# A change to a kernel

A Trainium2 kernel in Tile. Each change is traced through the code before it is run; then its result is given, and at the end why.

## The inputs

From the reference program:

~~~python
D_MODEL = 1024
BATCH = 1
SEQ = 512
DEPTH = 1
M_HEADS = 4
M_HEAD_DIM = D_MODEL // (2 * M_HEADS)
M_CHUNK = 64
CONV_W = 4
A_HEADS = 8
A_KV_GROUPS = 2
A_HPG = A_HEADS // A_KV_GROUPS
A_HEAD_DIM = D_MODEL // (2 * A_HEADS)
CMP_BLOCK = 32
CMP_STRIDE = 16
SEL_BLOCK = 64
SEL_TOP_N = 16
WINDOW = 512
Q_BLOCK = 128
FORCED_BONUS = 1e3
NUM_BUCKETS = 32
MAX_DISTANCE = 128
N_EXPERTS = 32
TOP_K = 4
D_EXPERT = D_MODEL
SWIGLU_LIMIT = 7.0
SWIGLU_ALPHA = 1.702
EXPERT_ROWS = 128
EPS = 1e-6
D_MIX = M_HEADS * M_HEAD_DIM + A_HEADS * A_HEAD_DIM
SPLIT_SIZES = (
    M_HEADS * M_HEAD_DIM,
    M_HEADS * M_HEAD_DIM,
    M_HEADS * M_HEAD_DIM,
    M_HEADS * M_HEAD_DIM,
    M_HEADS,
    M_HEADS,
    A_HEADS * A_HEAD_DIM,
    A_KV_GROUPS * A_HEAD_DIM,
    A_KV_GROUPS * A_HEAD_DIM,
    A_KV_GROUPS * A_HEAD_DIM,
    A_KV_GROUPS * A_HEAD_DIM,
    A_KV_GROUPS * A_HEAD_DIM,
    A_KV_GROUPS * A_HEAD_DIM,
    A_HEADS * 3,
)
D_IN = sum(SPLIT_SIZES)
def setup_inputs(seed: int = 0) -> dict:
    key = jax.random.key(seed)
    ks = jax.random.split(key, 24)
    nrm = lambda k, shape, s: jax.random.normal(k, shape, jnp.float32) * s
    L = DEPTH
    gate_base = jnp.concatenate([jnp.zeros((M_HEADS,), jnp.float32),
                                 jnp.linspace(3.0, 6.0, M_HEADS, dtype=jnp.float32)])
    return {
        "x": nrm(ks[0], (BATCH, SEQ, D_MODEL), 1.0),
        "c": nrm(ks[1], (BATCH, D_MODEL), 1.0),
        "w_ada": nrm(ks[2], (L, D_MODEL, 6 * D_MODEL), 0.5 * D_MODEL ** -0.5),
        "b_ada": nrm(ks[3], (L, 6 * D_MODEL), 0.02),
        "g_pre_mix": 1.0 + nrm(ks[4], (L, D_MODEL), 0.05),
        "g_post_mix": 1.0 + nrm(ks[5], (L, D_MODEL), 0.05),
        "g_pre_ffn": 1.0 + nrm(ks[6], (L, D_MODEL), 0.05),
        "g_post_ffn": 1.0 + nrm(ks[7], (L, D_MODEL), 0.05),
        "w_in": nrm(ks[8], (L, D_MODEL, D_IN), D_MODEL ** -0.5),
        "b_gates": gate_base + nrm(ks[9], (L, 2 * M_HEADS), 0.1),
        "conv_qk": nrm(ks[10], (L, CONV_W, 2 * M_HEADS * M_HEAD_DIM), CONV_W ** -0.5),
        "w_cmp_k": nrm(ks[11], (L, CMP_BLOCK, A_HEAD_DIM, A_HEAD_DIM), (CMP_BLOCK * A_HEAD_DIM) ** -0.5),
        "w_cmp_v": nrm(ks[12], (L, CMP_BLOCK, A_HEAD_DIM, A_HEAD_DIM), (CMP_BLOCK * A_HEAD_DIM) ** -0.5),
        "pos_cmp_k": nrm(ks[13], (L, CMP_BLOCK, A_HEAD_DIM), 0.1),
        "pos_cmp_v": nrm(ks[14], (L, CMP_BLOCK, A_HEAD_DIM), 0.1),
        "rel_bias": nrm(ks[15], (NUM_BUCKETS, A_HEADS), 0.5),
        "w_out": nrm(ks[16], (L, D_MIX, D_MODEL), D_MIX ** -0.5),
        "w_router": nrm(ks[17], (L, D_MODEL, N_EXPERTS), D_MODEL ** -0.5),
        "b_router": nrm(ks[18], (L, N_EXPERTS), 0.01),
        "w_up": nrm(ks[19], (L, N_EXPERTS, D_MODEL, 2 * D_EXPERT), D_MODEL ** -0.5),
        "b_up": nrm(ks[20], (L, N_EXPERTS, 2 * D_EXPERT), 0.01),
        "w_down": nrm(ks[21], (L, N_EXPERTS, D_EXPERT, D_MODEL), D_EXPERT ** -0.5),
        "b_down": nrm(ks[22], (L, N_EXPERTS, D_MODEL), 0.01),
    }
def setup_inputs(seed=0):
    import zlib
    import numpy as np
    out = dict(_drawn_inputs(seed))
    spreads = {}
    factors = {'g_post_ffn': 4.154, 'pos_cmp_k': 8.0, 'b_router': 3.367, 'b_up': 8.0, 'b_down': 8.0}
    for name, (base, spread) in spreads.items():
        noise = np.random.default_rng([zlib.crc32(name.encode()), seed]).standard_normal(out[name].shape)
        drawn = base * np.exp(spread * noise) if base else spread * noise
        out[name] = __import__('jax').numpy.asarray(drawn.astype(out[name].dtype))
    for name, factor in factors.items():
        out[name] = (out[name] * factor).astype(out[name].dtype)
    return out
~~~

## The kernel

This version passes the check below. Parts that the changes do not touch are left out, as marked.

~~~python
import math
from contextlib import ExitStack
import numpy as np
import concourse.bass as bass
import concourse.tile as tile
from concourse import mybir
F32 = mybir.dt.float32
F32R = mybir.dt.float32r
BF16 = mybir.dt.bfloat16
I32 = mybir.dt.int32
U32 = mybir.dt.uint32
AF = mybir.ActivationFunctionType
OP = mybir.AluOpType
AX = mybir.AxisListType
PSUM = bass.MemoryType.PSUM
DRAM = bass.MemoryType.DRAM
S = 512
D = 1024
NQ = 4
KT = 8
E = 32
NEG = -1e30
OOB = 1 << 14
# ... lines 24 to 35 stand in the diff
    for kd in KINDS:
        steps.append((SLOTS[kd], len(caps)))
        caps += SLOTS[kd]
    by = [*range(E0), *sorted(range(E0, E), key=lambda x: -caps[x])]
    assert len(caps) == E and KINDS.count("X") == 1 and KINDS[-1] == "S"
    return steps, [by.index(x) for x in range(E)], [caps[x] for x in by]
C_ID, C_IO, C_E, C_R, C_P0, C_J, C_KY, C_KP, C_K = 0, 128, 256, 288, 320, 321, 325, 357, 358
C_TI, C_TS, C_NM, C_VR, C_N = 0, 128, 256, 384, 385
def _const_main():
# ... lines 45 to 54 left out
    key = np.where(np.arange(32) < E0, 2.0 ** (22 - np.arange(32)), -np.arange(32))
# ... lines 56 to 73 left out
def mm3(nc, out, lh, ll, rh, rl, start, stop):
    nc.tensor.matmul(out, lhsT=lh, rhs=rh, start=start, stop=False)
    nc.tensor.matmul(out, lhsT=lh, rhs=rl, start=False, stop=False)
    nc.tensor.matmul(out, lhsT=ll, rhs=rh, start=False, stop=stop)
class K:
    def __init__(self, tc, A, dbg=None):
        self.tc, self.nc, self.A, self.dbg = tc, tc.nc, A, dbg or {}
# ... lines 81 to 90 stand in the diff
        self.last = self.nc.sync.dma_start(dst, src)
def emit(tc, A, dbg=None, stop_at=99):
    nc = tc.nc
    k = K(tc, A, dbg)
    es = ExitStack()
    cpool = es.enter_context(tc.tile_pool(name="const", bufs=1))
    dram = es.enter_context(tc.tile_pool(name="dram", bufs=1, space=DRAM))
    wpool = es.enter_context(tc.tile_pool(name="wts", bufs=5, side="right"))
    pk = ExitStack()
    kpool = pk.enter_context(tc.tile_pool(name="kw", bufs=1, side="right"))
    p1 = ExitStack()
    ps = p1.enter_context(tc.tile_pool(name="ps", bufs=2, space=PSUM))
    k.sp = p1.enter_context(tc.tile_pool(name="small", bufs=1))
    keep = p1.enter_context(tc.tile_pool(name="keep", bufs=8))
    mp = p1.enter_context(tc.tile_pool(name="mp", bufs=3))
    yp = p1.enter_context(tc.tile_pool(name="yp", bufs=9))
    pb = ExitStack()
    b2 = pb.enter_context(tc.tile_pool(name="b2", bufs=1))
    BUFS = {"r": NR, "P0": 8, "r2": 8, "hx": NX, "yt": 9, "L": 6, "P": 8}
    nb = [0]
    def t2(name, dt=F32, shape=(128, 512), tag="r"):
        nb[0] += 1
        pool = (kpool if tag in ("L", "P", "r2") else keep if tag == "P0" else yp if tag == "yt" else
                opool if tag in ("scr", "scr2", "h2", "hT2") else b2)
        return pool.tile(list(shape), dt, name=f"{name}_{nb[0]}", tag=tag, bufs=BUFS[tag])
    def pst(name, tag="z", shape=(128, 512)):
        nb[0] += 1
        return ps.tile(list(shape), F32, name=f"{name}_{nb[0]}", tag=tag)
# ... lines 119 to 124 left out
    ident = cst[:, C_ID:C_ID + 128]
# ... lines 126 to 150 left out
        pz = pst("bias", "s")
# ... lines 152 to 159 left out
        for kk in range(KT):
# ... lines 161 to 170 left out
        src = pb.rearrange("p (b j r) -> p j b r", b=4, j=4)[:, :, :, 0]
        dst = modT[:, part * 16:(part + 1) * 16].rearrange("p (j b) -> p j b", j=4)
        bias = prmT[:, R_BADA + part * 16:R_BADA + (part + 1) * 16].rearrange("p (j b) -> p j b", j=4)
        nc.vector.tensor_tensor(dst, src, bias, op=OP.add)
# ... lines 175 to 180 left out
        for _ in range(2):
# ... lines 182 to 198 left out
        nc.scalar.activation(r, t, AF.Exp, scale=-0.5)
# ... lines 200 to 219 left out
    for kk in range(KT):
        pz = pst("xT", "t")
# ... lines 222 to 227 left out
    def wchunk(name, segs, nk=KT, pools=None, after=None):
        W = sum(b - a for a, b in segs)
        res = []
        for k0 in range(0, KT, nk):
            pr_, ph_, pl_ = pools[k0 // nk] if pools else (wpool,) * 3
            raw = pr_.tile([128, nk, W], F32, name=f"{name}r{k0}", tag="w")
# ... lines 234 to 238 left out
            hi = ph_.tile([128, nk, W], F32R, name=f"{name}h{k0}", tag="w")
            lo = pl_.tile([128, nk, W], F32R, name=f"{name}l{k0}", tag="w")
# ... lines 241 to 252 left out
    for kk in range(KT):
# ... lines 254 to 262 left out
    y4 = dram.tile([S * 4, D], F32, name="y4")
# ... lines 264 to 283 left out
        pz = pst("zn", tag)
        sl = slice(q * 128, (q + 1) * 128)
        for kk in range(KT):
# ... lines 287 to 292 left out
        pz = pst("zt", "z")
        sl = slice(cb * 128, (cb + 1) * 128)
        for kk in range(KT):
# ... lines 296 to 298 left out
    def vm_of(w, half, after=None):
        res = []
# ... lines 301 to 313 left out
    nc.gpsimd.dma_start(bg, bass.AP(tensor=A["b_gates"].tensor, offset=A["b_gates"].offset, ap=[[0, 128], [1, 8]]))
# ... lines 315 to 325 left out
    nc.scalar.activation(lf, lf, AF.Exp, scale=-1.0)
# ... lines 327 to 353 left out
    def m_max():
        pu, pgr = pst("pu", "t"), pst("pgr", "t")
# ... lines 356 to 361 left out
        st = 1
# ... lines 363 to 368 left out
        cm = ur[cur]
# ... lines 370 to 416 left out
    def m_head(h):
# ... lines 418 to 442 left out
        for b in range(NQ):
# ... lines 444 to 450 left out
            dn = k.sp.tile([128, 2], F32, name=f"dn{h}{b}", tag="dn", bufs=4)
# ... lines 452 to 464 left out
        for nm, src in (("k", A["pos_cmp_k"]), ("v", A["pos_cmp_v"])):
# ... lines 466 to 474 left out
    def cmp_kv():
        wc = {}
        for nm, src in (("k", A["w_cmp_k"]), ("v", A["w_cmp_v"])):
            wc[nm] = mp.tile([128, 2, 8, 64], F32, name="wc" + nm, tag="w")
# ... lines 479 to 481 left out
        for j, nm in enumerate(("k", "v")):
# ... lines 483 to 582 left out
    def a_branch(h, g, br, tag):
# ... lines 584 to 586 left out
        for q in range(NQ):
# ... lines 588 to 592 left out
            nc.vector.tensor_tensor_reduce(out=Ls[q], in0=pS[:, :N], in1=big[h][:, 384 - 128 * q:384 - 128 * q + N],
                                           scale=-1.0, scalar=3e38, op0=OP.add, op1=OP.min,
# ... lines 595 to 612 left out
    def a_head(h):
# ... lines 614 to 616 left out
        first = True
        for br in range(2):
            for kt in range(NQ):
                for x in range(2):
                    nc.tensor.matmul(pY[:, kt * 128:512], lhsT=V[kt][:, br, g].rearrange("p a d -> p (a d)"),
                                     rhs=PT[br][TILE[kt]][x][:, cols(kt, kt, NQ)], start=first, stop=False)
                    first = False
# ... lines 624 to 635 left out
    def yw(kps):
        for kp in kps:
            raw, hi, lo = (wpool.tile([128, 2, D], dt, name=f"wo{n}{kp}", tag="w")
# ... lines 639 to 643 left out
    def ysp(kk, tag="hx"):
# ... lines 645 to 648 left out
    def y_mm(q, j, kks, tag):
        py = pst("y", tag)
        sl = slice(q * 128, (q + 1) * 128)
        sj = slice(j * 512, (j + 1) * 512)
        for kk in kks:
# ... lines 654 to 709 left out
    nc.gpsimd.dma_start(br_, bass.AP(tensor=A["b_router"].tensor, offset=A["b_router"].offset, ap=[[0, 128], [1, 32]]))
# ... lines 711 to 726 left out
    for kk in range(4):
# ... lines 728 to 735 left out
    for kk in range(4, 7):
# ... lines 737 to 742 left out
    pz = pst("crow", "z")
    for kk in range(KT):
# ... lines 745 to 762 left out
    h2d = dram.tile([S, D], F32, name="h2d")
# ... lines 764 to 766 left out
    def y_sum(q, kks):
        for j in range(2):
            y = P0[q, j]
            py = y_mm(q, j, kks, "sz"[j])
# ... lines 771 to 773 left out
    def norm(i, qs):
        s_ = k.sp.tile([128, len(qs)], F32, name=f"ss{i}{qs[0]}")
# ... lines 776 to 781 left out
    def x_mid(q):
        pl = plg[q // 2][:, q % 2 * 32:q % 2 * 32 + 32]
        for j in range(2):
            xs = xm[q][:, j * 512:(j + 1) * 512]
# ... lines 786 to 814 left out
    rt = es.enter_context(tc.tile_pool(name="rt", bufs=1, side="right"))
    w2pool = es.enter_context(tc.tile_pool(name="w2", bufs=NW - 5, side="right"))
    raws = []
    def rawtile(shape):
        p_ = w2pool if 0 < len(raws) % NW <= NW - 5 else wpool
        raws.append(p_.tile(shape, F32, name=f"raw{len(raws)}", tag="w"))
        return raws[-1]
    def up_w(src, kk, q=nc.sync):
        raw = rawtile([128, 2048])
        q.dma_start(raw, src[kk * 128:(kk + 1) * 128, :])
        return raw
    ahead = [up_w(A["w_up"][0, n // KT], n % KT) for n in range(NW - 1)]
    xg0 = rt.tile([128, D], F32, name="xg0")
# ... lines 828 to 843 left out
    def route(qs):
# ... lines 845 to 856 left out
        last = nc.vector.tensor_reduce(mb[:, sl], eoh[:, 0], op=OP.max, axis=AX.X)
        nc.vector.tensor_tensor(eoh[:, 1].rearrange("p n e j -> p (n e) j"), eoh[:, 0].rearrange("p n e j -> p (n e) j"),
                                cst[:, C_J:C_J + 4][:, None, :].to_broadcast([128, n * 32, 4]), op=OP.mult)
        nc.vector.tensor_reduce(tab[:, sl, 2], eoh[:, 1], op=OP.max, axis=AX.X)
        return last
# ... lines 862 to 869 left out
    for qs in ((0, 1), (2, 3)):
        last = route(qs)
        with tc.issue_after(last.ins):
# ... lines 873 to 875 left out
    if stop_at <= 4:
        po_.close(); p1.close(); es.close(); return
# ... lines 878 to 886 left out
                            op=OP.mult)
    nc.vector.tensor_copy(cnt, pp_[:, 128:160])
    nc.vector.tensor_tensor(g4, v8[:, :, 0:4], v8[:, :, 0:1].to_broadcast([128, NQ, 4]), op=OP.subtract)
    nc.scalar.activation(g4, g4, AF.Exp)
    nc.vector.tensor_reduce(gs4, g4, op=OP.add, axis=AX.X)
    nc.vector.reciprocal(gs4, gs4)
    nc.vector.tensor_tensor(g4, g4, gs4[:, :, None].to_broadcast([128, NQ, 4]), op=OP.mult)
# ... lines 894 to 900 stand in the diff
    sel = ep.tile([64, 2, 32], F32R, name="sel")
    for i in range(2):
        o = slice(32 * i, 32 * i + 32)
        nc.vector.tensor_copy(sel[o, 0], cst[o, C_ID + 32 * i:C_ID + 32 * i + 32])
# ... lines 905 to 911 stand in the diff
        for c, tg, src in ((0, "y", up_[:, 0:1024]), (1024, "l", up_[:, 1024:2048]), (2048, "y", dn_)):
            raw = ep.tile([64, 1024], F32, name=f"braw{c}", tag=tg)
            for r in (0, 32):
                nc.gpsimd.dma_start(raw[r:r + 32], src)
            if c == 1024:
                nc.gpsimd.tensor_scalar(raw, raw, 1.0, 1.0, op0=OP.add, op1=OP.mult)
            o = bt[0:64, c:c + 1024]
            nc.scalar.activation(o, raw, AF.Copy)
            nc.gpsimd.tensor_tensor(o[32:64], raw[32:64], o[32:64].bitcast(F32), op=OP.subtract)
    def indices(sets, tag):
        n = len(sets)
        pz = pq.tile([128, n, 4], F32, name=f"slot{tag}", tag="t")
        for i, parts in enumerate(sets):
            ohb = rt.tile([128, NQ, 128], BF16, name=f"oh{tag}{i}", tag="ohb", bufs=2)
            for pos_, vals, a, b in parts:
                nc.vector.tensor_tensor(ohb[:, :, a:b], cst[:, C_IO:C_IO + b - a][:, None, :].to_broadcast([128, NQ, b - a]),
                                        pos_[:, :, None].to_broadcast([128, NQ, b - a]), op=OP.is_equal)
                for q in range(NQ):
                    nc.tensor.matmul(pz[a:b, i, 0:3], lhsT=ohb[:, q, a:b], rhs=vals[:, q], start=(q == 0), stop=(q == 3))
        sv = rt.tile([128, n, 3], F32, name="sv" + tag, tag="sv", bufs=2)
        nc.vector.tensor_copy(sv, pz[:, :, 0:3])
        ti = rt.tile([128, n], I32, name="ti" + tag, tag="ti", bufs=3)
        di = rt.tile([128, n], I32, name="di" + tag, tag="di", bufs=3)
        nc.vector.scalar_tensor_tensor(ti, sv[:, :, 0], float(OOB), sv[:, :, 1], op0=OP.add, op1=OP.add)
        last = nc.vector.scalar_tensor_tensor(di, ti, 4.0, sv[:, :, 2], op0=OP.mult, op1=OP.add)
        return ti, di, last
    def half_w(src, c, k2):
        raw = rawtile([128, 2, 2, 512])
        for r in range(2):
            k.load(raw[:, r], src[(2 * k2 + r) * 128:(2 * k2 + r + 1) * 128, :].rearrange(
                "p (h c n) -> p h c n", h=2, c=2)[:, :, c, :])
        return raw
    def dn_w(src, c):
# ... lines 945 to 976 stand in the diff
    def mm_w(outs, xT, kk, ws, first, j=None, last=False):
        if j is not None:
            x = xT[0][:, kk, 128 * j:128 * j + 128]
            for c in range(2):
                for o, w in zip(outs, ws):
                    nc.tensor.matmul(o, lhsT=x, rhs=w[c], start=first and c == 0, stop=last and c == 1)
            return
        xh, xl = xT[0][:, kk, 0:128], xT[0][:, kk, 128:256]
        for o, (wh, wl) in zip(outs, ws):
            nc.tensor.matmul(o, lhsT=xh, rhs=wh, start=first, stop=False)
        for o, (wh, wl) in zip(outs, ws):
            nc.tensor.matmul(o, lhsT=xl, rhs=wh, start=False, stop=False)
        for o, (wh, wl) in zip(outs, ws):
            nc.tensor.matmul(o, lhsT=xh, rhs=wl, start=False, stop=False)
    def mm_b(outs, sel_, c0):
# ... lines 992 to 1024 stand in the diff
        nc.vector.scalar_tensor_tensor(l, pg_, 7.0, l, op0=OP.min, op1=OP.mult)
    def act_end(l, sg):
        nc.vector.scalar_tensor_tensor(l, sg, SG7, l, op0=OP.min, op1=OP.mult)
# ... lines 1028 to 1114 stand in the diff
        nc.gpsimd.tensor_copy(byx[:, :, 0], posm)
        nc.gpsimd.tensor_copy(byx[:, :, 1], tab[:, :, 2])
        bxT = bx[0:64, 256:768]
        key = ep.tile([128, 2, 32], F32, name="key")
        one = ep.tile([128, 2], F32, name="keycol")
        pz = ptile("byx", "t")
        for h in range(4):
# ... lines 1122 to 1128 left out
        rank = one[:, 1:2]
        nc.vector.tensor_reduce(rank, key[:, 1], op=OP.add, axis=AX.X)
        nc.vector.tensor_scalar(sel[:, 1], cst[0:64, C_R:C_R + 32], rank[0:64], None, op0=OP.is_equal)
        perm = ep.tile([64, 2, 32], F32, name="perm")
        nc.gpsimd.memset(perm, 0.0)
        for i in range(2):
            o = slice(32 * i, 32 * i + 32)
            nc.vector.tensor_copy(perm[o, i], sel[o, 1].bitcast(F32))
        for q in range(NQ):
            nc.tensor.transpose(pz[0:64, 1, q * 128:(q + 1) * 128], byx[:, q].rearrange("p a e -> p (a e)"), ident)
        nc.scalar.activation(bxT, pz[0:64, 1], AF.Copy)
        yield
        nc.tensor.matmul(pz[:, 0, 32:64], lhsT=cst[0:32, C_P0:C_P0 + 1].to_broadcast([32, 128]), rhs=perm[0:32, 0],
                         start=True, stop=True)
        xi = ep.tile([1, 64], I32, name="xi")
        nc.vector.tensor_copy(xi[:, 0:32], pz[0:1, 0, 32:64])
# ... lines 1145 to 1148 left out
        pos2 = rt.tile([128, NQ, 33], F32, name="pos2")
        tab2 = rt.tile([128, NQ, 3, 32], BF16, name="tab2")
# ... lines 1151 to 1159 left out
    def more(rank, xi):
# ... lines 1161 to 1172 left out
        pz = pq.tile([128, 512], F32, name="capr", tag="t")
# ... lines 1174 to 1183 left out
        for st in (1, 2, 4, 8, 16):
# ... lines 1185 to 1198 left out
        nc.vector.tensor_reduce(xt_[:, 3:4], xb[:, 1], op=OP.add, axis=AX.X)
        nc.vector.tensor_tensor(xt_[:, 1:2], xt_[:, 1:2], xt_[:, 3:4], op=OP.add)
        nc.vector.tensor_copy(xt_[:, 2:3], pend[:, 31:32])
        xrow = ep.tile([128, 2, XB], F32, name="xrow")
        for c in range(2):
            pz = pq.tile([128, 512], F32, name=f"xrow{c}", tag="t")
            nc.tensor.transpose(pz[:, 0:128], xt_[:, c:c + 1].to_broadcast([128, 128]), ident)
            nc.vector.tensor_copy(xrow[:, c], pz[:, 0:XB])
        nc.vector.tensor_copy(xi[:, 32:32 + XB], xrow[0:1, 0])
        nc.vector.tensor_copy(xi[:, 60:61], xt_[0:1, 2:3])
        nc.vector.tensor_scalar(xi[:, 61:62], xt_[0:1, 2:3], 1.0, None, op0=OP.min)
        selx = ep.tile([128, XB], F32, name="selx")
        k32 = ep.tile([128, 1], F32, name="k32")
        for i in range(4):
            o = slice(32 * i, 32 * i + 32)
            nc.vector.tensor_scalar(k32[o], cst[o, C_P0:C_P0 + 1], -32.0 * i, None, op0=OP.add)
        nc.vector.tensor_scalar(selx, xrow[:, 0], k32, None, op0=OP.is_equal)
        return selx, xrow
    def wsrc(e, dyn):
        if not dyn:
            return A["w_up"][0, e], A["w_down"][0, e]
        return tuple(A[n][0, bass.ds(e, 1)].rearrange("a d f -> (a d) f") for n in ("w_up", "w_down"))
    def prep(some):
        sets, own = [], []
        for i in some:
            kd, e = steps[i]
            p_, t_ = (posm, tab) if i < E0 else tb[2:]
            if len(kd) > 1:
                new = [[(p_[:, :, e + h], t_[:, :, :, e + h], sum(kd[:h]), sum(kd[:h + 1])) for h in range(len(kd))]]
            else:
                new = [[(p_[:, :, x], t_[:, :, :, e], 0, 128)] for x in ((e, 32) if kd[0] > 128 else (e,))]
            sets += new
            own += [i] * len(new)
        ti, di, last = indices(sets, f"s{some[0]}")
# ... lines 1233 to 1321 stand in the diff
                nc.tensor.transpose(pz[:, 0, b * 128:(b + 1) * 128],
                                    colp[:, 2, 4 * j + b:4 * j + b + 1].to_broadcast([128, 128]), ident)
            nc.scalar.activation(g[:, j * 512:(j + 1) * 512], pz[:, 0], AF.Copy)
        return g
    def partial(q, y, more=False):
        yv = y4[q * 512:(q + 1) * 512, :].rearrange("(p j) d -> p j d", j=4)
        yl = []
        for i in range(2):
            t = rawtile([128, 2, D])
# ... lines 1331 to 1335 left out
            yl.append(t)
        for j in range(4):
            if j == 0 and not more:
                nc.scalar.activation(y, yl[0][:, 0], AF.Copy, scale=g4[:, q, 0:1])
# ... lines 1340 to 1342 left out
    def ytile(i):
        if i % 2 == 0:
            nb[0] += 1
            yqs[:] = [ep.tile([128, 2, D], F32, name=f"yq{nb[0]}", tag=f"t{ysl[i // 2]}")]
        return yqs[0][:, i % 2]
    def finish(q, y, nm):
        ssf = ep.tile([128, 1], F32, name=f"ssf{nm}{q}", tag="ssf", bufs=2)
        scr = ep.tile([128, D], F32, name=f"scrf{nm}{q}", tag="y")
        nc.scalar.activation(scr, y, AF.Square, accum_out=ssf)
        nc.gpsimd.tensor_tensor(y, y, gp2, op=OP.mult)
        r = rstd_of(ssf, D, f"rf{nm}{q}")
        nc.vector.scalar_tensor_tensor(y, y, r, xm[q], op0=OP.mult, op1=OP.add)
        k.load(A["out"][0, q * 128:(q + 1) * 128, :], y)
    ti, di = idx[len(steps) - 1][0]
    tf = ep.tile([128, 1 + NQ], F32, name="tf")
    nc.vector.tensor_scalar(tf[:, 0:1], ti, 1.0, None, op0=OP.add)
    nc.vector.tensor_scalar(tf[:, 1:], cst[:, C_J:C_J + 4], -128.0, tf[:, 0:1], op0=OP.mult, op1=OP.add)
    oht = ep.tile([128, NQ, 128], F32R, name="oht", tag="y")
    nc.vector.tensor_tensor(oht, cst[:, C_IO:C_IO + 128][:, None, :].to_broadcast([128, NQ, 128]),
                            tf[:, 1:, None].to_broadcast([128, NQ, 128]), op=OP.is_equal)
    gl = ep.tile([128, NQ, 5], F32, name="gl")
    nc.vector.tensor_tensor(gl[:, :, 0:4], cst[:, C_J:C_J + 4][:, None, :].to_broadcast([128, NQ, 4]),
                            tab2[:, :, 2, E - 1:E].to_broadcast([128, NQ, 4]), op=OP.is_equal)
    nc.vector.tensor_tensor(gl[:, :, 0:4], gl[:, :, 0:4], g4, op=OP.mult)
    nc.vector.tensor_reduce(gl[:, :, 4], gl[:, :, 0:4], op=OP.add, axis=AX.X)
# ... lines 1368 to 1375 stand in the diff
        partial(q, yq[q])
    yh, yl_ = (ep.tile([128, D], F32R, name=f"yr{t}", tag=t) for t in ("l", "sg"))
    k.split(yh, yl_, py)
    for q in range(NQ):
        pc = ptile("comb", ("uA", "uB", "t", "uA")[q])
        for n in range(2):
            for i, w in enumerate((yh, yl_)):
# ... lines 1383 to 1386 left out
        else:
            nc.scalar.activation(yq[q], pc, AF.Copy, scale=gl[:, q, 4:5])
# ... lines 1389 to 1392 left out
    ys = etile("y")
    nc.scalar.activation(ys, py, AF.Copy)
    scatter(ys, di)
    free[:] = [0, 1, 2]
    ysl = [0, 1]
    nm_ = nc.values_load(xi[0:1, 61:62], min_val=0, max_val=1, skip_runtime_bounds_check_because=why)
    with tc.For_i(0, nm_, 1):
        nx = nc.values_load(xi[0:1, 60:61], min_val=0, max_val=XB, skip_runtime_bounds_check_because=why)
        with tc.For_i(0, nx, 1) as i:
            ev = nc.values_load(xi[0:1, bass.ds(i + 32, 1)], min_val=0, max_val=31, skip_runtime_bounds_check_because=why)
            selc = ep.tile([128, 1], F32R, name="selc")
            nc.vector.tensor_copy(selc, selx[:, bass.ds(i, 1)])
            px = ep.tile([128, NQ], F32, name="px")
            bx = ep.tile([128, 1], F32, name="bx")
            nc.vector.tensor_copy(bx, xrow[:, 1, bass.ds(i, 1)])
            nc.vector.tensor_scalar(px, posm[:, :, bass.ds(ev, 1)].rearrange("p q a -> p (q a)"), bx, None,
                                    op0=OP.subtract)
            tx = ep.tile([128, NQ, 3], BF16, name="tx")
# ... lines 1411 to 1427 stand in the diff
            finish(q, yq[q], "2")
    es.close()
_INS = ['x', 'w_ada', 'w_in', 'b_gates', 'w_cmp_k', 'w_cmp_v', 'pos_cmp_k', 'pos_cmp_v', 'rel_bias', 'w_out', 'w_router',
        'b_router', 'w_up', 'b_up', 'w_down', 'b_down']
_PRM = ['b_ada', 'g_pre_mix', 'g_post_mix', 'g_pre_ffn', 'g_post_ffn', 'c', 'conv_qk']
def _stage(inputs):
    prm = np.concatenate([np.asarray(inputs[n]).reshape(-1, 128) for n in _PRM])
    return {"cst": _const_main(), "oh": _const_bucket(), "prm": prm}
def kernel(**inputs):
# ... lines 1437 to 1441 left out
    for n, a in named:
        arrays[f"in_{n}_dram"] = a
        A[n] = nc.dram_tensor(f"in_{n}_dram", a.shape, mybir.dt.from_np(a.dtype), kind="ExternalInput").ap()
    A["out"] = nc.dram_tensor("out_0_dram", (1, S, D), F32, kind="ExternalOutput").ap()
# ... lines 1446 to 1449 left out
~~~

## The check

Each version is built for the chip and then run in the instruction-level simulator with its race detector on. The run must end, and the outputs must be finite and agree with the reference within bounds. A version can fail by a data race, a semaphore race, a deadlock, NaN or inf, wrong values, a read of memory that it has not written, or a refusal by the build. The simulator fills memory that was never written with NaN and refuses most reads of bytes that still belong to an earlier tile. Tile gives a tile its slot at its first write; tiles of one tag take their slots in the order in which the code first writes them, while other ready work may be reordered; a deadlock over slots is found when the kernel is built.

## Change 1, to the kernel above

~~~diff
--- before.py
+++ after.py
@@ -24,12 +24,12 @@
 NR = 14
 NX = 16
 NK = 4
-NW = 9
-NH = 4
-NL = 2
+NW = 8
+NS = 4
+GP = 512
 SG7 = 1.0 / (1.0 + math.exp(-1.702 * 7.0))
-SLOTS = {"S": (128,), "X": (256,), "H": (64, 64)}
-KINDS = "SSHHXHSSHSSHSSSHSSSHSSHS"
+SLOTS = {"S": (128,), "X": (192,), "H": (64, 64)}
+KINDS = "SSHSSHSSHSXSHSSHSSHSHSHS"
 E0 = 2
 def _steps():
     steps, caps = [], []
@@ -81,10 +81,13 @@
     def out_dbg(self, name, src):
         if name in self.dbg:
             self.nc.gpsimd.dma_start(self.dbg[name], src)
-    def split(self, hi, lo, src, scale=None):
+    def split(self, hi, lo, src, c=None, scale=None):
         nc = self.nc
         if scale is None:
-            return (nc.scalar.activation(hi, src, AF.Copy), nc.vector.tensor_sub(lo, src, hi.bitcast(F32)))
+            a = nc.scalar.activation(hi, src, AF.Copy)
+            if c is not None:
+                hi, src = hi[:, 0:c], src[:, 0:c]
+            return a, nc.vector.tensor_sub(lo, src, hi.bitcast(F32))
         return (nc.scalar.activation(hi, src, AF.Copy, scale=scale),
                 nc.vector.scalar_tensor_tensor(lo, src, scale, hi.bitcast(F32), op0=OP.mult, op1=OP.subtract))
     def load(self, dst, src):
@@ -894,7 +897,7 @@
     po_.close()
     p1.close()
     ep = es.enter_context(tc.tile_pool(name="ex", bufs=1))
-    wp = es.enter_context(tc.tile_pool(name="ew", bufs=4, side="right"))
+    wp = es.enter_context(tc.tile_pool(name="ew", bufs=NS, side="right"))
     pq = es.enter_context(tc.tile_pool(name="pse", bufs=1, space=PSUM))
     k.sp = ep
     bt = ep.tile([128, 3072], F32R, name="bt")
@@ -905,7 +908,6 @@
     cmb = [ep.tile([128, 2, 64], F32R, name=f"cmb{i}") for i in range(2)]
     for t in cmb:
         nc.vector.tensor_copy(t[64:128], cst[64:128, C_ID + 64:C_ID + 128][:, None, :].to_broadcast([64, 2, 64]))
-    xg = [xg0, ep.tile([128, D], F32, name="xg1")]
     scat = []
     def bias_rows():
         up_, dn_ = A["b_up"][0], A["b_down"][0]
@@ -945,32 +947,36 @@
         raw = rawtile([128, 2, 1024])
         k.load(raw, src[c * 256:(c + 1) * 256, :].rearrange("(k p) n -> p k n", p=128))
         return raw
-    def wsplit(raw):
+    def wsplit(raw, pool=True):
         nb[0] += 1
         f = raw if len(raw.shape) == 2 else raw.rearrange("p a n -> p (a n)") if len(raw.shape) == 3 else raw.rearrange(
             "p a b n -> p (a b n)")
-        hi, lo = (wp.tile([128, 2048], F32R, name=f"w{t}{nb[0]}", tag=t, bufs=n) for t, n in (("hi", NH), ("lo", NL)))
-        k.split(hi, lo, f)
+        hi, lo = (wp.tile([128, 2048], F32R, name=f"w{t}{nb[0]}", tag=t) for t in ("hi", "lo"))
+        c = 2048 - GP if pool else 2048
+        k.split(hi, lo[:, 0:c], f, c)
+        if pool:
+            nc.gpsimd.tensor_tensor(lo[:, c:], f[:, c:], hi[:, c:].bitcast(F32), op=OP.subtract)
         return [(hi[:, n * 512:(n + 1) * 512], lo[:, n * 512:(n + 1) * 512]) for n in range(4)]
-    gat = [0]
-    def gather(ti):
-        t = xg[gat[0] % 2]
-        gat[0] += 1
-        k.last = nc.gpsimd.indirect_dma_start(out=t, out_offset=None, in_=h2d,
-                                              in_offset=bass.IndirectOffsetOnAxis(ap=ti, axis=0),
+    def gather(ti, n=128):
+        k.last = nc.gpsimd.indirect_dma_start(out=xg0[0:n], out_offset=None, in_=h2d,
+                                              in_offset=bass.IndirectOffsetOnAxis(ap=ti[0:n], axis=0),
                                               bounds_check=S - 1, oob_is_err=False)
-        return t
+        return xg0[0:n]
     free = [0, 1, 2]
     def tsplit(src, nm, kd=(128,)):
         nb[0] += 1
         s_ = free.pop(0)
-        pz = pq.tile([128, 8, 128], F32, name=f"{nm}T{nb[0]}", tag="t")
+        n = sum(kd)
+        pz = pq.tile([128, 8, n], F32, name=f"{nm}T{nb[0]}", tag="t")
         for kk in range(KT):
-            nc.tensor.transpose(pz[:, kk, :], src[:, kk * 128:(kk + 1) * 128], ident)
+            nc.tensor.transpose(pz[:, kk, :], src[:, kk * 128:(kk + 1) * 128], ident[0:n, 0:n])
         t = ep.tile([128, 8, 256], F32R, name=f"{nm}t{nb[0]}", tag=f"t{s_}")
-        w = kd[0] if len(kd) > 1 else 128
-        v = t.rearrange("p k (e c s) -> p (k e) c s", c=2, s=w)
-        return t, k.split(v[:, :, 0], v[:, :, 1], pz.rearrange("p k (e s) -> p (k e) s", s=w)), s_
+        w = kd[0]
+        v = t[:, :, 0:2 * n].rearrange("p k (e c s) -> p k e c s", c=2, s=w)
+        if n == 2 * w:
+            v = t.rearrange("p k (e c s) -> p (k e) c s", c=2, s=w)
+            return t, k.split(v[:, :, 0], v[:, :, 1], pz.rearrange("p k (e s) -> p (k e) s", s=w)), s_
+        return t, k.split(v[:, :, 0, 0], v[:, :, 0, 1], pz), s_
     def ptile(nm, tag):
         nb[0] += 1
         return pq.tile([128, 2, 512], F32, name=f"{nm}{nb[0]}", tag=tag)
@@ -992,33 +998,33 @@
         for n, o in enumerate(outs):
             nc.tensor.matmul(o, lhsT=sel_.to_broadcast([64, 128]), rhs=bt[0:64, c0[n]:c0[n] + 512], start=False,
                              stop=True)
-    def mm_c(ps_, cm, c0):
-        for n, pt in enumerate(ps_):
-            nc.scalar.activation(bt[64:128, c0 + 1024 * n:c0 + 1024 * n + 1024], pt[64:128].rearrange("p a n -> p (a n)"),
-                                 AF.Copy)
-        for n, pt in enumerate(ps_):
-            for h in range(2):
-                c = c0 + 1024 * n + 512 * h
-                nc.tensor.matmul(pt[0:64, h], lhsT=cm, rhs=bt[:, c:c + 512], start=False, stop=True, skip_group_check=True)
-    def up_gen(xT, wsrc, sel_, act_, j=None, gate=(), between=iter(())):
-        pg_, pl_ = ptile("ug", "uA"), ptile("ul", "uB")
-        outs = [pg_[:, 0], pg_[:, 1], pl_[:, 0], pl_[:, 1]]
-        for kk in range(KT):
-            with ExitStack() as st:
-                for g in gate[:1] if kk < 2 else gate:
-                    st.enter_context(tc.issue_after(g.ins))
-                w = wsplit(ahead.pop(0) if ahead else up_w(wsrc, kk))
-            mm_w(outs, xT, kk, w, kk == 0, j, kk == KT - 1)
-            next(between, None)
-            if kk < KT - 1:
-                yield
-        if j is None:
-            mm_b(outs, sel_, (0, 512, 1024, 1536))
-        else:
-            mm_c((pg_, pl_), sel_, 0)
-        if j is None or j == 1:
-            free.append(xT[2])
-        yield lambda: act_(*(t.rearrange("p a n -> p (a n)") for t in (pg_, pl_)))
+    def low(pt, c0):
+        for h in range(2):
+            if c0[1] == c0[0] + 512:
+                nc.scalar.activation(bt[64:128, c0[0]:c0[0] + 1024], pt[64:128].rearrange("p a n -> p (a n)"), AF.Copy)
+                return
+            nc.scalar.activation(bt[64:128, c0[h]:c0[h] + 512], pt[64:128, h], AF.Copy)
+    def comb(pt, cm, c0):
+        for h in range(2):
+            nc.tensor.matmul(pt[0:64, h], lhsT=cm, rhs=bt[:, c0[h]:c0[h] + 512], start=False, stop=True,
+                             skip_group_check=True)
+    flat = lambda t: t.rearrange("p a n -> p (a n)")
+    later = []
+    def after_tiles(n, fn):
+        later.append([n, fn])
+    def tick(end=False):
+        for x in later:
+            x[0] -= 1
+        while True:
+            x = next((x for x in later if x[0] <= 0 or end), None)
+            if x is None:
+                break
+            if x[1]() is False:
+                if end:
+                    raise AssertionError
+                x[0] = 1
+                break
+            later.remove(x)
     def act_part(pg_, pl_, l, sg):
         nc.vector.tensor_scalar(l, pl_, 8.0, -6.0, op0=OP.min, op1=OP.max)
         nc.scalar.activation(sg, pg_, AF.Sigmoid, scale=1.702)
@@ -1028,87 +1034,123 @@
     def etile(tag):
         nb[0] += 1
         return ep.tile([128, D], F32, name=f"{tag}{nb[0]}", tag=tag)
-    def up2_gen(xTs, wsrc, sel_, res):
-        for c in range(2):
-            pu = [ptile("u2", "uA"), ptile("u2", "uB")]
-            for k2 in range(4):
-                w = wsplit(half_w(wsrc, c, k2))
-                for b in range(2):
-                    for r in range(2):
-                        mm_w([pu[b][:, 0], pu[b][:, 1]], xTs[b], 2 * k2 + r, w[2 * r:2 * r + 2],
-                             k2 == 0 and r == 0)
-                if k2 < 3:
-                    yield
+    class Up:
+        def __init__(self, xTs, kd, sel_, n):
+            self.xTs, self.kd, self.sel, self.n = xTs, kd, sel_, n
+            self.l, self.sg = etile("l"), etile("sg")
+            self.aTs = []
+        def tile(self, j, kk, w):
+            pair = len(self.kd) > 1
+            if kk == 0:
+                self.p = (ptile("ug", "uA"), ptile("ul", "uB"))
+            pg_, pl_ = self.p
+            mm_w([pg_[:, 0], pg_[:, 1], pl_[:, 0], pl_[:, 1]], self.xTs[0], kk, w, kk == 0, j if pair else None, kk == KT - 1)
+            if kk < KT - 1:
+                return
+            if not pair:
+                mm_b([pg_[:, 0], pg_[:, 1], pl_[:, 0], pl_[:, 1]], self.sel[0], (0, 512, 1024, 1536))
+                act_part(flat(pg_), flat(pl_), self.l, self.sg)
+                after_tiles(2, lambda: act_end(self.l, self.sg))
+                self.turn(4)
+            else:
+                low(pl_, (1024, 1536))
+                low(pg_, (0, 512))
+                def rest(o=slice(64 * j, 64 * j + 64)):
+                    comb(pl_, self.sel[j], (1024, 1536))
+                    comb(pg_, self.sel[j], (0, 512))
+                    act_part(flat(pg_)[0:64], flat(pl_)[0:64], self.l[o], self.sg[o])
+                after_tiles(self.n + 2, rest)
+                if j == 1:
+                    after_tiles(self.n + 3, lambda: act_end(self.l, self.sg))
+                    self.turn(self.n + 5)
+            if j == len(self.kd) - 1:
+                free.append(self.xTs[0][2])
+        def turn(self, n, b=0):
+            def f():
+                if not free:
+                    return False
+                self.aTs.append(tsplit(self.sg[0:64], "a", (64,)) if b else
+                                tsplit(self.l, "a", (128,) if self.kd[0] > 128 else self.kd))
+            after_tiles(n, f)
+    class Up2(Up):
+        def tile(self, c, k2, w):
+            if k2 == 0:
+                self.p = (ptile("u2", "uA"), ptile("u2", "uB"))
+            p = self.p
             for b in range(2):
-                mm_b([pu[b][:, 0], pu[b][:, 1]], sel_, (512 * c, 1024 + 512 * c))
-            def act_():
-                for b in range(2):
-                    sg, l = pu[b][:, 1], res[b][:, 512 * c:512 * c + 512]
-                    act_part(pu[b][:, 0], pu[b][:, 1], l, sg)
-                    act_end(l, sg)
+                for r in range(2):
+                    mm_w([p[b][:, 0], p[b][:, 1]], self.xTs[b], 2 * k2 + r, w[2 * r:2 * r + 2], k2 == 0 and r == 0,
+                         (None, 0)[b], k2 == 3 and r == 1)
+            if k2 < 3:
+                return
+            cs = (512 * c, 1024 + 512 * c)
+            mm_b([p[0][:, 0], p[0][:, 1]], self.sel[0], cs)
+            low(p[1], cs)
+            def act_(b):
+                o = slice(0, (128, 64)[b])
+                sg, l = p[b][o, 1], (self.l, self.sg)[b][o, 512 * c:512 * c + 512]
+                act_part(p[b][o, 0], p[b][o, 1], l, sg)
+                act_end(l, sg)
+            act_(0)
+            def rest():
+                comb(p[1], self.sel[1], cs)
+                act_(1)
+            after_tiles(2, rest)
             if c == 1:
-                free.extend(x[2] for x in xTs)
-            yield act_
-    def down_gen(aTs, tags, wsrc, sel_, ws, out_, j=None):
-        pys = [ptile("dn", t) for t in tags]
-        for c in range(4):
-            w = ws.pop(0) if ws else wsplit(dn_w(wsrc, c))
-            for aT, py in zip(aTs, pys):
-                for b in range(2):
-                    mm_w([py[:, 0], py[:, 1]], aT, 2 * c + b, w[2 * b:2 * b + 2], c == 0 and b == 0, j, c == 3 and b == 1)
-            if c < 3:
-                yield
-        for py in pys:
-            if j is None:
-                mm_b([py[:, 0], py[:, 1]], sel_, (2048, 2560))
-            else:
-                mm_c((py,), sel_, 2048)
-        if j is None or j == 1:
-            for aT in aTs:
-                free.append(aT[2])
-        out_([py.rearrange("p a n -> p (a n)") for py in pys])
-        yield
+                free.extend(x[2] for x in self.xTs)
+                self.turn(4)
+                self.turn(5, 1)
     def scatter(ys, di):
-        st = nc.gpsimd.indirect_dma_start(out=y4, out_offset=bass.IndirectOffsetOnAxis(ap=di, axis=0), in_=ys,
+        n = ys.shape[0]
+        st = nc.gpsimd.indirect_dma_start(out=y4, out_offset=bass.IndirectOffsetOnAxis(ap=di[0:n], axis=0), in_=ys,
                                           in_offset=None, bounds_check=S * 4 - 1, oob_is_err=False)
         for s_ in scat:
             tc.declare_no_dep(st.ins, s_.ins, reason="every expert writes rows of its own")
         scat.append(st)
     class Down:
-        def __init__(self, aTs, kd, wds, sel_, dis, tags=("dn",)):
-            self.wds, self.ws, self.ys = wds, [[] for _ in wds], None
-            self.gens = [down_gen(aTs, tags, w, s_, self.ws[j], self.out(dis, j if len(kd) > 1 else None),
-                                  j if len(kd) > 1 else None)
-                         for j, (w, s_) in enumerate(zip(wds, sel_))]
-            self.done = [0] * len(wds)
-        def out(self, dis, j):
-            def f(pys):
-                if j is None:
-                    for py, di in zip(pys, dis):
-                        ys = etile("y")
-                        nc.scalar.activation(ys, py, AF.Copy)
-                        scatter(ys, di)
-                    return
-                if j == 0:
-                    self.ys = etile("y")
-                nc.scalar.activation(self.ys[64 * j:64 * j + 64], pys[0][0:64], AF.Copy)
-                if j == 1:
-                    scatter(self.ys, dis[0])
-            return f
-        def ahead(self, j, n):
-            c = self.done[j] + len(self.ws[j])
-            for i in range(c, min(c + n, 4)):
-                self.ws[j].append(wsplit(dn_w(self.wds[j], i)))
-        def run(self, j, n):
-            for _ in range(n):
-                next(self.gens[j])
-                self.done[j] += 1
+        def __init__(self, up, kd, sel_, dis, out=None):
+            self.up, self.kd, self.sel, self.dis, self.out = up, kd, sel_, dis, out
+        def tile(self, j, c, w):
+            two, pair = self.kd[0] > 128, len(self.kd) > 1
+            if c == 0:
+                assert len(self.up.aTs) == 1 + two
+                self.p = [ptile("dn", t) for t in (("dn", "uA") if two else ("dn",))]
+            js = (None, 0) if two else (j if pair else None,)
+            for aT, py, jj in zip(self.up.aTs, self.p, js):
+                for b in range(2):
+                    mm_w([py[:, 0], py[:, 1]], aT, 2 * c + b, w[2 * b:2 * b + 2], c == 0 and b == 0, jj, c == 3 and b == 1)
+            if c < 3:
+                return
+            for b, (py, jj) in enumerate(zip(self.p, js)):
+                if jj is None:
+                    mm_b([py[:, 0], py[:, 1]], self.sel[0], (2048, 2560))
+                    if self.out:
+                        self.out(flat(py))
+                        continue
+                    ys = etile("y")
+                    nc.scalar.activation(ys, flat(py), AF.Copy)
+                    after_tiles(2, lambda ys=ys: scatter(ys, self.dis[0]))
+                else:
+                    low(py, (2048, 2560))
+                    def rest(py=py, jj=jj):
+                        comb(py, self.sel[b if two else jj], (2048, 2560))
+                        if jj == 0:
+                            self.ys = etile("y")
+                        nc.scalar.activation(self.ys[64 * jj:64 * jj + 64], flat(py)[0:64], AF.Copy)
+                    after_tiles(1 if two else 2, rest)
+                    if two:
+                        after_tiles(4, lambda: scatter(self.ys[0:64], self.dis[1]))
+                    elif jj == 1:
+                        after_tiles(4, lambda: scatter(self.ys, self.dis[0]))
+            if j == len(self.kd) - 1:
+                for aT in self.up.aTs:
+                    free.append(aT[2])
     NB = 2
-    NA = 2
     XB = 16
     why = "the values are counts of the routing"
     steps, _, caps = _steps()
     XS = KINDS.index("X")
+    assert KINDS[XS + 1] == "S" and KINDS[XS - 1] == "S"
     def tables():
         bx = etile("sg")
         byx = bx[:, 0:256].rearrange("p (q a e) -> p q a e", q=NQ, a=2)
@@ -1233,89 +1275,109 @@
         for n, i in enumerate(own):
             idx.setdefault(i, []).append((ti[:, n:n + 1], di[:, n:n + 1]))
         return last
+    def tiles(i):
+        def grp(kd, c, n):
+            return [[(c, j, x) for x in range(n)] for j in range(len(kd))]
+        us, ds = [], []
+        if i < len(steps):
+            kd = steps[i][0]
+            us = grp((0, 0), "x", 4) if kd[0] > 128 else grp(kd, "u", 8)
+        if i > 0:
+            ds = grp(steps[i - 1][0], "d", 4)
+        if len(us) == 1 and len(ds) == 2:
+            us = [us[0][:4], us[0][4:]]
+        if len(us) == 2 and len(ds) == 1:
+            ds = [ds[0][:2], ds[0][2:]]
+        return [t for n in range(max(len(us), len(ds))) for g in (us, ds) for t in g[n:n + 1] for t in t]
+    plan = [(i, t) for i in range(len(steps) + 1) for t in tiles(i)]
+    ready, srcs = [], {}
+    def source(i, j):
+        if (i, j) not in srcs:
+            x = steps[i][1] + j
+            srcs[i, j] = wsrc(x, False) if i < E0 else wsrc(
+                nc.values_load(xi[0:1, x:x + 1], engines=(mybir.EngineType.SP,), min_val=0, max_val=31,
+                               skip_runtime_bounds_check_because=why), True)
+        return srcs[i, j]
+    def parts():
+        while plan and len(ready) < NS:
+            i, (c, j, x) = plan.pop(0)
+            with ExitStack() as st:
+                if i == 0:
+                    for g in gate[:1] if x < 2 else gate:
+                        st.enter_context(tc.issue_after(g.ins))
+                raw = (ahead.pop(0) if ahead else up_w(source(i, j)[0], x) if c == "u" else half_w(source(i, 0)[0], j, x)
+                       if c == "x" else dn_w(source(i - 1, j)[1], x))
+                ready.append(wsplit(raw, i > 0))
+        return ready.pop(0)
     idx, tb = {}, []
     first = prep([0])
     xT = gather(idx[0][0][0])
     after = k.last.ins
     with tc.issue_after(after):
         ahead.append(up_w(A["w_up"][0, (NW - 1) // KT], (NW - 1) % KT, nc.gpsimd))
-        nc.gpsimd.memset(xg[1], 0.0)
-    xT = tsplit(xT, "x")
+    xT = [tsplit(xT, "x")]
+    gate = (first,) + xT[0][1]
     with tc.issue_after(after):
         between = tables()
         next(between)
     prep([1])
-    prev = None
+    down = None
     with tc.issue_after(after):
         bias_rows()
     nh = 0
+    by_hand = ExitStack()
     for i, (kd, e) in enumerate(steps):
-        ws_ = []
-        for x in range(e, e + len(kd)):
-            ws_.append(wsrc(x, False) if i < E0 else wsrc(
-                nc.values_load(xi[0:1, x:x + 1], engines=(mybir.EngineType.SP,), min_val=0, max_val=31,
-                               skip_runtime_bounds_check_because=why), True))
-        wus, wds = zip(*ws_)
-        sel_ = [sel[:, int(i >= E0), x:x + 1] for x in range(e, e + len(ws_))]
+        if i == 2:
+            by_hand.enter_context(tc.manual_schedule(engines={mybir.EngineType.PE, mybir.EngineType.Activation,
+                                                              mybir.EngineType.DVE, mybir.EngineType.Pool}))
+        sel_ = [sel[:, int(i >= E0), x:x + 1] for x in range(e, e + len(kd))]
         two, pair = kd[0] > 128, len(kd) > 1
-        if pair:
+        if pair or two:
             cm = cmb[nh % 2]
             nh += 1
-            nc.gpsimd.tensor_copy(cm[0:64], sel[:, 1, e:e + 2][:, :, None].to_broadcast([64, 2, 64]))
-            sel_ = [cm[:, j] for j in range(2)]
-        xs = [gather(ti) for ti, _ in idx[i + 1]] if i + 1 < len(steps) else []
+            nc.gpsimd.tensor_copy(cm[0:64, 0:len(kd)], sel[:, 1, e:e + len(kd)][:, :, None].to_broadcast([64, len(kd), 64]))
+            sel_ = [cm[:, j] for j in range(2)] if pair else sel_ + [cm[:, 0]]
+        nx = idx[i + 1] if i + 1 < len(steps) else []
         kn = steps[i + 1][0] if i + 1 < len(steps) else ()
-        if two:
-            l = [etile("l"), etile("sg")]
-            g_ = up2_gen(xT, wus[0], sel_[0], l)
-            ups = [(g_, 4), (g_, 4)]
-        else:
-            l, sg = [etile("l")], etile("sg")
-            if pair:
-                ups = [(up_gen(xT, wus[j], sel_[j], lambda pg_, pl_, o=slice(64 * j, 64 * j + 64): act_part(
-                    pg_[0:64], pl_[0:64], l[0][o], sg[o]), j), 8) for j in range(2)]
+        nxt = []
+        if nx:
+            xg = gather(nx[0][0])
+        evs = tiles(i)
+        up = (Up2 if two else Up)(xT, kd, sel_, 1 if any(t[0] == "d" for t in evs) and len(steps[i - 1][0]) > 1 else 0)
+        def turn_x(b=0):
+            if not free:
+                return False
+            nxt.append(tsplit(xg if b == 0 else xg2[0], "x", (128,) if kn[0] > 128 and b == 0 else (64,) if b else kn))
+            if b == 0 and len(nx) > 1:
+                xg2.append(gather(nx[1][0], 64))
+        xg2 = []
+        for n, (c, j, x) in enumerate(evs):
+            w = parts()
+            if c == "d":
+                down.tile(j, x, w)
             else:
-                ups = [(up_gen(xT, wus[0], sel_[0], lambda pg_, pl_: act_part(pg_, pl_, l[0], sg),
-                               gate=((first,) + xT[1]) if i == 0 else (), between=between if i == 0 else iter(())), 8)]
-        dns = []
-        if prev is not None:
-            pd, pn = prev
-            dns = [(0, 4), (1, 4)] if pn == "H" else [(0, 4)] if pn == "X" or len(ups) == 1 else [(0, 2), (0, 2)]
-        if len(ups) < len(dns):
-            ups = [(ups[0][0], 4), (ups[0][0], 4)]
-        nxt = None
-        for n, (g_, c) in enumerate(ups):
-            fin = None
-            for _ in range(c):
-                fin = next(g_)
-            last = n == len(ups) - 1
-            if n < len(dns):
-                pd.ahead(dns[n][0], NA)
-            if last:
+                up.tile(j, x, w)
                 if i == 0:
-                    rank, xi, pos2, tab2 = tb
-                if i + 1 >= E0 and (i + 1 - E0) % NB == 0 and i + 2 < len(steps):
-                    prep(range(i + 2, min(i + 2 + NB, len(steps))))
-                if i == XS + 3:
-                    selx, xrow = more(rank, xi)
-                if xs:
-                    nxt = tsplit(xs[0], "x", kn)
-            if fin:
-                fin()
-            if last and not two:
-                act_end(l[0], sg)
-            if n < len(dns):
-                pd.run(*dns[n])
-        aTs = [tsplit(a, "a", kd) for a in l]
-        if len(xs) > 1:
-            nxt = [nxt, tsplit(xs[1], "x")]
+                    next(between, None)
+                    if x == 7:
+                        rank, xi, pos2, tab2 = tb
+                if nx and x == (5, 3)[two] and j == (len(kd) - 1 if not two else 1):
+                    after_tiles(1, turn_x)
+            if n == 2 and i + 1 >= E0 and (i + 1 - E0) % NB == 0 and i + 2 < len(steps):
+                prep(range(i + 2, min(i + 2 + NB, len(steps))))
+            if n == 3 and i == XS + 3:
+                selx, xrow = more(rank, xi)
+            tick()
+        if len(nx) > 1:
+            turn_x(1)
+        assert len(nxt) == len(nx)
+        xT = nxt
         if i + 1 < len(steps):
-            prev = (Down(aTs, kd, wds, sel_, [di for _, di in idx[i]], ("dn", "uA") if two else ("dn",)),
-                    "X" if two else "H" if pair else "S")
-        xT = nxt
+            down = Down(up, kd, sel_, [di for _, di in idx[i]])
+    by_hand.close()
+    tick(True)
     def gp2_rows():
-        g = xg[gat[0] % 2]
-        gat[0] += 1
+        g = xg0
         for j in range(2):
             pz = ptile("gp2", "t")
             for b in range(4):
@@ -1368,8 +1430,9 @@
     gp2 = gp2_rows()
     ysl = list(free)
     pys = []
-    for _ in down_gen(aTs, ("dn",), wds[0], sel_[0], [], pys.extend):
-        pass
+    down = Down(up, kd, sel_, [], pys.append)
+    for c, j, x in tiles(len(steps)):
+        down.tile(j, x, parts())
     py = pys[0]
     yq = [ytile(q) for q in range(NQ)]
     for q in range(2):
@@ -1411,17 +1474,14 @@
             nc.vector.tensor_copy(tx, tab[:, :, :, bass.ds(ev, 1)].rearrange("p q c a -> p q (c a)"))
             ti, di, _ = indices([[(px, tx, 0, 128)]], "x")
             wu, wd = wsrc(ev, True)
-            l, sg = etile("l"), etile("sg")
-            for fin in up_gen(tsplit(gather(ti), "x"), wu, selc[0:64], lambda pg_, pl_: act_part(pg_, pl_, l, sg)):
-                pass
-            fin()
-            act_end(l, sg)
-            def out_(pys):
-                ys = etile("y")
-                nc.scalar.activation(ys, pys[0], AF.Copy)
-                scatter(ys, di)
-            for _ in down_gen([tsplit(l, "a")], ("dn",), wd, selc[0:64], [], out_):
-                pass
+            up = Up([tsplit(gather(ti), "x")], (128,), [selc[0:64]], 0)
+            for kk in range(KT):
+                up.tile(0, kk, wsplit(up_w(wu, kk)))
+            tick(True)
+            down = Down(up, (128,), [selc[0:64]], [di])
+            for c in range(4):
+                down.tile(0, c, wsplit(dn_w(wd, c)))
+            tick(True)
         yq = [ytile(q) for q in range(NQ)]
         for q in range(NQ):
             partial(q, yq[q])
~~~

### Trace

1. The hunks in order.
 - Constants: `NW` 9→8. `NH`/`NL` (4 and 2) give way to `NS = 4`. `GP = 512` is new, X goes 256→192, and `KINDS` is reordered.
 - `split`: a column limit `c` for the subtraction.
 - `wp`: tags `hi` and `lo`, 4 slots each.
 - `xg1` is dropped; `gather` uses `xg0[0:n]`.
 - `wsplit`: the last 512 columns of `lo` move to Pool.
 - `tsplit`: n of 64 or 128.
 - `mm_c` becomes `low` and `comb`. A `later` list with `after_tiles` and `tick` is new.
 - The generators become `Up`, `Up2` and `Down`, touching PSUM tags uA, uB, dn and t, SBUF tags l, sg and y, and the `free` list.
 - `tiles`, `plan`, `parts` and `source`: weight tiles are split ahead, up to 4.
 - Main loop: `manual_schedule` over PE, Activation, DVE and Pool from step 2.
 - Tail and dynamic loop use the new classes.

2. Constants. `KINDS` is S S H S S H S S H S X S H S S H S S H S H S H S: 24 steps, 8 of them H, so 32 caps. X is at 10, with S at 9 and 11. The asserts hold. Which constants use the cap of 192 is left out.

3. Space. `wp` goes from 6 tiles of 8 KiB to 8 (+16 KiB). `w2pool` loses one slot (-8 KiB) and `xg1` goes (-4 KiB). Net growth is 4 KiB per partition. The other pools are partly left out, so no total can be formed.

4. `wsplit` operands. DVE writes `lo[:, 0:1536]` and Pool writes `lo[:, 1536:2048]`. Both read `hi`, which ACT writes over all 2048 columns. All are in SBUF, legal for Pool. The bytes are complete before the matmuls. Each Pool subtraction depends on the ACT copy of the same tile; this edge matters below.

5. `tsplit` for 64 rows. `pz` is [128, 8, 64], 2 KiB, one bank. `ident[0:64, 0:64]` matches `src` of 64 partitions. With kd (64,), n=64 and w=64, so n != 2w and the last return is taken, writing columns 0:64 and 64:128. `mm_w` with j=0 reads columns 0:128 as `lhsT`. This closes.

6. Late binding in `Down.tile`. `rest` uses `b` unbound by default arguments. For X the loop ends with b=1, and only the jj=0 entry makes a `rest`, so `self.sel[1]` is `cm[:, 0]`. For a pair `jj` is bound. Correct.

7. `ti`/`di` slots, 3 each. From step 3 on, `prep` at step i reuses the slot of steps i-4 and i-3, whose scatters are issued by step i-1. At step 1 the `di` of step 0 is still pending (its scatter runs at step 2, n=0). The gather at step 2 needs only `ti`, and that `di` write is outside the manual block. No printed cycle closes here.

8. `free` around X.
 - Step 10 runs x4, d2, x4, d2. The last x tile is at n=9; it returns two slots, and `turn_x` takes one in the same tick.
 - d3 of step 9 at n=11 returns another. `turn(4)` fires at step 11 n=0 and `turn(5)` at n=1, so `free` is empty and `len(aTs)` is 2 before Down's c=0 at n=8.
 - `turn_x` at n=5 returns False and retries. At n=7 `up.tile` frees one slot and `turn_x` takes it.
 - `turn` of step 11 fails at n=10. At n=11 the down tile frees two slots and it succeeds. The `break` therefore does not delay entries behind it at n=11.

9. Down of X, step 11, n=11, c=3. With `two` true, `js` is (None, 0).
 - First b=0: `ys = etile("y")`, the ACT copy writes it, and `after_tiles(2, lambda ys=ys: scatter(ys, self.dis[0]))` defers its reader.
 - Then b=1: `low` on ACT, `after_tiles(1 if two else 2, rest)`, and a second scatter with count 4.
 - The tick at n=11 brings the counts to 1, 0 and 3, so `rest` runs. It calls `self.ys = etile("y")` and ACT writes `self.ys[0:64]`. The first scatter has not yet been issued.

10. How many slots has tag `y`? `etile` is `ep.tile([128, D], F32, ..., tag=tag)` with no `bufs`, and `ep` has `bufs=1`. One slot. The second `y` tile's first write must therefore wait for the first tile's release, which waits for its scatter on Pool.

11. Can that scatter run before the waiting ACT copy? It is called in the tick of step 12, n=0. Before it the code issues on Pool the `cm` copy and the gather. Then `parts()` refills `ready` from 3 to 4 with one `wsplit(raw, i > 0)`, where i > 0. That gives, in code order:
 - ACT: copy into the second `y` tile, ..., copy into `hi` of the new weight tile.
 - Pool: subtraction reading that `hi`, ..., scatter of the first `y` tile.

12. Is code order binding? `by_hand` enters `tc.manual_schedule` at i == 2 for Activation and Pool among others, and closes after the loop. Its name and engine set say that these engines keep the written order. The Trainium skill's PSUM page says the ScalarE and GpSimd queues are strict FIFO, so neither can overtake on the chip. The cycle is:
 - the second `y` copy waits for the scatter;
 - the scatter stands behind the Pool subtraction;
 - the subtraction waits for `hi`;
 - `hi` stands behind the second `y` copy.
Does any other slot break it? `tsplit`'s ACT copy precedes the second `y` write and adds no freedom. The cycle is in the static trace and does not depend on routing.

13. Other deferred `y` uses. For a pair, j=0's `rest` makes `ys`, j=1 reuses it, and the scatter follows at 4 ticks, well before the next S output. For S after S, the scatter falls at n=0 of the next step and the next `y` write comes near that step's end. Only X writes two `y` tiles 0 ticks apart with a reader 1 tick later.

14. PSUM around it. X's Down takes uA at step 11 n=8, after `act_part` read it at n=7. Its `rest` ends reading before step 12's `ptile("ug", "uA")` in code order. No cycle from that tag.

15. Weighing. The `y` slot cycle at the end of X's Down is certain whenever written order is kept on ACT and Pool, and would be met when slots are assigned at build. Space and the left-out capacity constants are only possible faults. The forecast is a deadlock over the single `y` slot, most likely found by the build.

Verdict before the run: it deadlocks (chance of passing: 8 in 100).

### Result

The version deadlocked.

~~~text
DeadlockException: Deadlock detected!
Tile raw187_8555 (needed by I-8556, InstDMACopy from kernel.py::827) is waiting for a slot of tag 'w' of pool 'w2' (bufs=3); all of that tag's slots are held by raw179_8422, raw185_8520, raw186_8538.
Tile ug931_8429 (needed by I-8431, InstMatmult from kernel.py::988) is waiting for a slot of tag 'uA' of pool 'pse' (bufs=1); all of that tag's slots are held by dn921_8289.
Tile y927_8414 (needed by I-8415, InstActivation from kernel.py::1139) is waiting for a slot of tag 'y' of pool 'ex' (bufs=1); all of that tag's slots are held by y925_8397.
If the tiles on a line above must be live at the same time, raise bufs= for their tag or give some of them another tag.
  line 1506, in kernel: with tile.TileContext(nc) as tc:
~~~

## Trying a fix

Step 12 found it: y927 waits on y925, whose deferred scatter stands too late; ug931 waits on dn921 behind it. X's first scatter must precede `rest` in its tick; delaying `rest` would cross uA. Separately, the loop's `gather` overwrites `gp2` in `xg0`; rebuild it before `finish`.

~~~diff
--- before.py
+++ after.py
@@ -1130,5 +1130,5 @@
                     ys = etile("y")
                     nc.scalar.activation(ys, flat(py), AF.Copy)
-                    after_tiles(2, lambda ys=ys: scatter(ys, self.dis[0]))
+                    after_tiles(1 if two else 2, lambda ys=ys: scatter(ys, self.dis[0]))
                 else:
                     low(py, (2048, 2560))
@@ -1483,4 +1483,5 @@
                 down.tile(0, c, wsplit(dn_w(wd, c)))
             tick(True)
+        gp2_rows()
         yq = [ytile(q) for q in range(NQ)]
         for q in range(NQ):
~~~

Both entries reach zero in the tick of step 11, n=11, and the scatter stands ahead of `rest` in `later`, so Pool issues it before any subtraction that needs a later `hi`. The second `y` write then has a reader ahead of it. Rebuilding `gp2` adds no tile but relies on `colp` still being live. Later slot cycles, likely space limits and values of the left-out code remain the risks; a pass is more likely than not. Chance of passing: 77 in 100.

The patched version passed the check.

The pass confirms the earlier scatter; which path the overflow loop took is not shown, and no run tested `gp2_rows()` alone; the patched version was not run on a chip. The patch cures the fault and keeps the change, but the second copy waits for the first scatter. "must precede" is too strong: by the code, a free slot such as `sg` would do. "adds no tile" is false: it adds two PSUM tiles, `ptile("gp2", "t")`. That `colp` is live there was a guess.

## Why change 1 failed

A slot stays held until its tile's last reader is done, so that reader may not stand behind work that waits for the next tile of the slot. This comes from `bufs=1` and the message; the fixed order is read from `manual_schedule`. Before the change, `scatter(ys, di)` stood before the next `etile("y")`. The `gp2` rule is read from the code, not shown by a run: two tiles in `xg` alternated, so the loop's `gather` left `gp2` alone.

On a chip. The build stops while the instructions are being ordered, so no program exists and nothing reaches a chip.

The trace in hindsight. The forecast was right. Steps 9 to 12 decided it. The tile numbers agree: y927, then `l` and `sg` (928, 929), one `wsplit` (930), ug931.

Step 7 is inexact in "From step 3 on". Step 1 reads `idx[2]` before its own `prep`, which covers steps 3 and 4, so a `prep` of step 2 likely stands in left-out lines. With 3 slots, the `prep` at step 3 then reuses step 1's slot, whose scatter falls at step 3, n=0, and the one at step 5 reuses step 2's. The slots of steps i-4 and i-3 are reused from step 7 on. Its conclusion stands.

Step 1 notes that `xg1` is dropped, but no step follows that to `gp2`, which the dynamic loop's `gather` overwrites before `finish` reads it.

The meaning of `manual_schedule` in step 12 was inferred from its name; the result supports it. Step 3's open space total is settled by the patched version's pass, which left the pools unchanged. Steps 2 and 3 rested partly on left-out lines.

To carry over. When a tile's last reader is deferred while engines keep written order, check for each tag that the reader is traced before the first write of the tile that takes the slot again, which for a one-slot tag is the next tile. Otherwise, look on the reader's engine for the blocked write itself, or for work between them that waits, directly or through another engine, for that write or for work behind it. When a change drops one of two alternating buffers, check what still has to be read from the one that stays.
